# A change to a kernel

A Trainium2 kernel in raw Bass. Each change is traced through the code before it is run; then its result is given, and at the end why.

## The inputs

From the reference program:

~~~python
D_MODEL = 1024
BATCH = 1
SEQ = 1024
DEPTH = 1
CHUNK = 64
POOL_WIDTH = 512
POOL_WINDOWS = (2, 4, 8, 16)
POOL_GROUPS = len(POOL_WINDOWS)
POOL_GROUP_DIM = POOL_WIDTH // POOL_GROUPS
HEAD_DIM = 64
N_Q_HEADS = 8
N_KV_HEADS = 2
GQA_GROUP = N_Q_HEADS // N_KV_HEADS
WINDOW = 128
WINDOW_CHUNKS = WINDOW // CHUNK
ROPE_THETA = 500000.0
ROT_DIM = HEAD_DIM // 4
Q_WIDTH = N_Q_HEADS * HEAD_DIM
KV_WIDTH = N_KV_HEADS * HEAD_DIM
IN_WIDTH = POOL_WIDTH + Q_WIDTH + 2 * KV_WIDTH + 2 * D_MODEL
SPLITS = (POOL_WIDTH,
          POOL_WIDTH + Q_WIDTH,
          POOL_WIDTH + Q_WIDTH + KV_WIDTH,
          POOL_WIDTH + Q_WIDTH + 2 * KV_WIDTH,
          POOL_WIDTH + Q_WIDTH + 2 * KV_WIDTH + D_MODEL)
PEER_HEADS = 8
PEER_QDIM = 256
PEER_HALF = PEER_QDIM // 2
N_KEYS = 128
N_EXPERTS = N_KEYS * N_KEYS
PEER_TOPK = 16
PEER_BLOCK = 128
EPS = 1e-6
kernel_name = "chunk_causal_pool_swa_peer_hybrid"
_drawn_inputs = setup_inputs
def setup_inputs(seed: int = 0) -> dict:
    key = jax.random.key(seed)
    ks = jax.random.split(key, 17)
    f32 = jnp.float32
    n = lambda k, shape: jax.random.normal(k, shape, f32)
    return {
        "x": n(ks[0], (BATCH, SEQ, D_MODEL)),
        "g_mix": 1.0 + 0.02 * n(ks[1], (DEPTH, D_MODEL)),
        "w_in": n(ks[2], (DEPTH, D_MODEL, IN_WIDTH)) * D_MODEL ** -0.5,
        "w_pool_grp": n(ks[3], (DEPTH, POOL_GROUPS, POOL_GROUP_DIM, POOL_GROUP_DIM)) * POOL_GROUP_DIM ** -0.5,
        "pool_scale": 1.0 + 0.02 * n(ks[4], (DEPTH, POOL_WIDTH)),
        "attn_sinks": 0.5 * n(ks[5], (DEPTH, N_Q_HEADS)),
        "w_branch_pool": n(ks[6], (DEPTH, POOL_WIDTH, D_MODEL)) * POOL_WIDTH ** -0.5,
        "w_branch_attn": n(ks[7], (DEPTH, Q_WIDTH, D_MODEL)) * Q_WIDTH ** -0.5,
        "w_out": n(ks[8], (DEPTH, D_MODEL, D_MODEL)) * D_MODEL ** -0.5,
        "g_ffn": 1.0 + 0.02 * n(ks[9], (DEPTH, D_MODEL)),
        "w_peer_q": n(ks[10], (DEPTH, D_MODEL, PEER_HEADS * PEER_QDIM)) * D_MODEL ** -0.5,
        "peer_keys_1": n(ks[11], (DEPTH, N_KEYS, PEER_HALF)) * PEER_HALF ** -0.5,
        "peer_keys_2": n(ks[12], (DEPTH, N_KEYS, PEER_HALF)) * PEER_HALF ** -0.5,
        "expert_down": n(ks[13], (DEPTH, N_EXPERTS, D_MODEL)) * D_MODEL ** -0.5,
        "expert_up": n(ks[14], (DEPTH, N_EXPERTS, D_MODEL)) * PEER_HEADS ** -0.5,
        "g_final": 1.0 + 0.02 * n(ks[15], (D_MODEL,)),
    }
def setup_inputs(seed=0):
    import zlib
    import numpy as np
    out = dict(_drawn_inputs(seed))
    spreads = {}
    factors = {'g_mix': 2.83, 'pool_scale': 9.47, 'attn_sinks': 64.0, 'g_final': 23.536, 'g_ffn': 22.391}
    for name, (base, spread) in spreads.items():
        noise = np.random.default_rng([zlib.crc32(name.encode()), seed]).standard_normal(out[name].shape)
        drawn = base * np.exp(spread * noise) if base else spread * noise
        out[name] = __import__('jax').numpy.asarray(drawn.astype(out[name].dtype))
    for name, factor in factors.items():
        out[name] = (out[name] * factor).astype(out[name].dtype)
    return out
~~~

## The kernel

This version passes the check below. Parts that the changes do not touch are left out, as marked.

~~~python
from contextlib import ExitStack
import concourse.bass as bass
from concourse import mybir
import numpy as np
P = 128
D = 1024
KD = D // P
T = 1024
TG = 512
NG = T // TG
TT = TG // P
NBLK = T // P
POOL_W = 512
NPOOL = 4
PAD = 16
NH = 8
HD = 64
CH = 64
WK = CH + P
PH = 8
NK = 128
TOPK = 16
NSEL = PH * TOPK
NEXP = NK * NK
EPS = 1e-6
STAGES = 2
NEG_BIG = -3.4028234e38
# ... lines 28 to 34 stand in the diff
U32 = mybir.dt.uint32
I32 = mybir.dt.int32
# ... lines 37 to 40 left out
SLOT_MERGE = 10
# ... lines 42 to 44 left out
C_IDENT = 0
# ... lines 46 to 48 left out
C_IOTA = C_MASK + 4 * WK
NCONST = C_IOTA + P
V_GMIX, V_GFFN, V_PSCALE = 0, KD, 2 * KD
V_SINK = V_PSCALE + NPOOL
# ... lines 53 to 58 stand in the diff
    for j in range(4):
        jobs += [("q", j)]
        if j:
            jobs += [("rot", j)]
    jobs += [("grp", 0), ("rot", 4)] + [("grp", j) for j in range(1, NPOOL)]
    jobs += [("sc", 0, i) for i in range(4)]
    for t in range(TT):
# ... lines 66 to 74 stand in the diff
    for h in range(PH):
        for i in range(2):
            if h + 1 < PH:
                jobs += [("pq", h + 1, i)]
            jobs += [("ss", h, i)]
# ... lines 80 to 86 left out
def mixer(nc, io, scr):
    with ExitStack() as ctx:
        def sb(name, shape, dt=F32):
            return ctx.enter_context(nc.sbuf_tensor(name, shape, dt))
        def sem(name):
            return ctx.enter_context(nc.semaphore(name))
# ... lines 93 to 116 left out
        sg = sb("sg", [P, 2, 2, TG])
        smask = sb("smask", [P, 4, NK])
        small = sb("small", [P, 72])
        vtop = sb("vtop", [P, 2, 2, TOPK])
        itop = sb("itop", [P, 2, TT, TOPK], U32)
        itopf = sb("itopf", [P, 2, TT, TOPK])
        cand = sb("cand", [P, 2, TOPK, TOPK])
        cmask = sb("cmask", [P, 2, TOPK * TOPK])
        ctop = sb("ctop", [P, TT, TOPK], U32)
# ... lines 126 to 128 left out
        vals = sb("vals", [P, 2, TT, TOPK])
        gsm = sb("gsm", [P, 2, TT])
        eidx = sb("eidx", [P, TT, NSEL], I32)
        gate = sb("gate", [P, TT, NSEL])
        dots = sb("m_dots", [P, NMIX, NSEL])
        idx = sb("m_idx", [P, NMIX, NSEL], I32)
        mT = h[:].rearrange("p t d -> p (t d)").rearrange("p (k n) -> p k n", k=KD)
        qd = ypT
        s12 = pooled[:].rearrange("p a n -> p (a n)").rearrange("p (h i t c) -> p h i t c", h=2, i=2, t=TT)
# ... lines 138 to 161 left out
        m_ready = sem("m_ready")
        exp_ready = sem("exp_ready")
# ... lines 164 to 169 stand in the diff
        x2_out = sem("x2_out")
# ... lines 171 to 182 left out
        h2_in = [sem(f"m_h2_in{i}") for i in range(NMIX)]
        idx_copied = sem("m_idx_copied")
        down_in = [sem(f"m_down_in{i}") for i in range(TT)]
        dot_done = sem("m_dot_done")
        gffn_in = sem("gffn_in")
        act_ready = sem("m_act_ready")
        act_out = sem("m_act_out")
# ... lines 190 to 195 stand in the diff
            frees["xT2", k] = (hT_ready, KD + k + 1, 2 * KD)
        for j in range(NPOOL):
            frees["p", j] = (p_ready, j + 1, NPOOL)
            frees["grp", j] = (yp_ready, j + 1, NPOOL)
            frees["q", j] = (raw_ready, j + 2, 5)
# ... lines 201 to 204 left out
        for t in range(TT):
            for i in range(4):
                frees["sc", t, i] = (exp_ready, 9 * t + 2 * i + 2, 9 * TT)
                frees["pT", t, i] = (prT_ready, 4 * t + i + 1, 4 * TT)
            frees["pv", t] = (ya_ready, t + 1, TT)
            frees["yaT", t] = (yaT_ready, t + 1, TT)
# ... lines 211 to 218 stand in the diff
                frees["pq", hd, i] = (qd_ready, 2 * hd + i + 1, 2 * PH)
                frees["ss", hd, i] = (ss_ready, 2 * hd + i + 1, 2 * PH)
        by_number = {n: job for job, n in JOBS.items()}
        def bank(*job):
            return banks[JOBS[job] % NBANK]
        def wait_job(eng, g, *job):
            eng.wait_ge(job_full, (g + 1) * NJ + JOBS[job] + 1)
        block = ctx.enter_context(nc.Block())
        @block.sync
        def _(sp):
            for dst, src in ((const, io["const"]), (vecs, io["vecs"]), (keys, io["keys"]),
                             (wgrp, io["wgrp"]), (gffn, io["gffn"])):
                sp.dma_start(dst[:], src).then_inc(consts_in, 16)
# ... lines 232 to 234 left out
            for g in range(NG):
                if g == 0:
                    load_group(0)
                for s in range(NSLOT):
# ... lines 239 to 244 left out
                    if g and s == SLOT_OUT + KD - 1:
                        sp.wait_ge(dot_done, NSEL)
# ... lines 247 to 280 left out
        def _(pe):
            pe.sem_inc(job_full, NJ)
            pe.wait_ge(consts_in, 16 * 5)
            for g in range(NG):
# ... lines 285 to 293 left out
                def product(out, w, act, ks):
                    for i, k in enumerate(ks):
                        ins = nc.tensor.matmul(out[:], w[:, k * P:(k + 1) * P], act[:, i],
                                               start=i == 0, stop=i == len(ks) - 1)
                    ins.then_inc(job_full, 1)
                def project(job, s, act=hT, ks=range(KD)):
                    out = begin(*job)
                    w = weights(s)
                    product(out, w, act, ks)
                def turn(job, src):
                    out = begin(*job)
                    for i, a in enumerate(src):
                        ins = nc.tensor.transpose(out[:, i * P:(i + 1) * P], a, ident)
# ... lines 307 to 316 left out
                for t in range(TT):
                    for k in range(KD):
                        ins = nc.tensor.matmul(out[:, t * P:(t + 1) * P], hT[:, k, t * P:(t + 1) * P],
# ... lines 320 to 339 left out
                def scores(t):
# ... lines 341 to 347 left out
                    for i in range(4):
                        out = begin("sc", t, i)
                        nc.tensor.matmul(out[:, 0:2 * WK], const[:, C_ROWS:C_ROWS + P], mask, start=True, stop=False)
                        for e in range(2):
                            ins = nc.tensor.matmul(out[:, e * WK:(e + 1) * WK], qz[:, 2 * i + e, t * P:(t + 1) * P],
                                                   kT[:, t * P:t * P + WK], start=False, stop=e == 1)
                        ins.then_inc(job_full, 1)
                scores(0)
                for t in range(TT):
                    for i in range(4):
                        pe.wait_ge(exp_ready, g * 9 * TT + 9 * t + 2 * i + 2)
# ... lines 359 to 364 stand in the diff
                        pe.wait_ge(v_ready, g + 1)
                    for hd in range(NH):
                        kv = slice(hd // 4 * HD, (hd // 4 + 1) * HD)
                        nc.tensor.matmul(out[:, hd * HD:(hd + 1) * HD], prT[:, 2 * hd], v[:, t, kv], start=True, stop=False)
                        ins = nc.tensor.matmul(out[:, hd * HD:(hd + 1) * HD], prT[:, 2 * hd + 1], v[:, t + 1, kv],
                                               start=False, stop=True)
                    ins.then_inc(job_full, 1)
                    pe.wait_ge(ya_ready, g * TT + t + 1)
# ... lines 373 to 380 stand in the diff
                        pe.wait_ge(yaT_ready, g * TT + TT)
                    product(begin("bp", m), w, ypT, range(4))
                    product(begin("ba", m), w, yaT, range(4, 8))
                wo = [weights(SLOT_OUT + k) for k in range(KD)]
                pe.wait_ge(merged, g * KD + KD)
                for t in range(TT):
                    for n in range(2):
                        out = begin("xo", t, n)
                        for k in range(KD):
                            ins = nc.tensor.matmul(out[:], mT[:, k, t * P:(t + 1) * P], wo[k][:, n * 512:(n + 1) * 512],
                                                   start=k == 0, stop=k == KD - 1)
                        ins.then_inc(job_full, 1)
# ... lines 393 to 398 left out
                for hd in range(PH):
                    for i in range(2):
# ... lines 401 to 404 left out
                        for t in range(TT):
                            ins = nc.tensor.matmul(out[:, t * P:(t + 1) * P], qd[:, (2 * hd + i) % 4, t * P:(t + 1) * P],
                                                   keys[:, i], start=True, stop=True)
                        ins.then_inc(job_full, 1)
                pe.wait_ge(ss_ready, g * 2 * PH + 2 * PH)
                pe.wait_ge(qd_ready, g * 2 * PH + 2 * PH)
                pe.sem_inc(job_full, NJ - len(JOBS))
        @block.scalar
        def _(act):
            act.wait_ge(consts_in, 16 * 5)
            def norm(g, n):
# ... lines 416 to 421 left out
                    for t in range(TT):
                        ins = nc.scalar.activation(h[:, t], x[:, t], ACT.Square, accum_out=ssq[:, t:t + 1])
# ... lines 424 to 438 left out
            for g in range(NG):
# ... lines 440 to 445 left out
                for j in range(NPOOL):
                    wait_job(act, g, "p", j)
                    nc.scalar.activation(pT[:, j, PAD:], bank("p", j)[:], ACT.Copy).then_inc(p_ready, 1)
                def keep_raw(i, *job):
# ... lines 450 to 452 left out
                    nc.scalar.activation(raw[:, i % 2], bank(*job)[:], ACT.Copy).then_inc(raw_ready, 1)
                keep_raw(0, "k")
                wait_job(act, g, "v")
                nc.scalar.activation(v[:, 1:1 + TT].rearrange("p t c -> p (t c)"), bank("v")[:], ACT.Copy).then_inc(v_ready, 1)
# ... lines 457 to 462 left out
                def expon(t):
# ... lines 464 to 467 left out
                    for hd in range(NH):
                        src = bank("sc", t, hd // 2)[:, hd % 2 * WK:(hd % 2 + 1) * WK]
                        nc.scalar.activation(pr[:, hd, CH:], src, ACT.Exp, bias=negm[:, hd:hd + 1], scale=HD ** -0.5,
                                             accum_out=rs[:, hd:hd + 1]).then_inc(exp_ready, 1)
# ... lines 472 to 486 stand in the diff
                    n = 2 * hd + i
# ... lines 488 to 490 left out
                    nc.scalar.activation(qd[:, n % 4], bank("pq", hd, i)[:], ACT.Copy).then_inc(qd_ready, 1)
                def gate_exp(hd):
                    act.wait_ge(garg_ready, g * PH + hd + 1)
                    nc.scalar.activation(vals[:, hd % 2], vals[:, hd % 2], ACT.Exp).then_inc(gexp_ready, 1)
                keep_q(0, 0)
                keep_q(0, 1)
                for hd in range(PH):
                    if hd == HOIST and g + 1 < NG:
                        norm(g + 1, 0)
                    for i in range(2):
# ... lines 501 to 505 left out
                        nc.scalar.activation(s12[:, hd % 2, i].rearrange("p t c -> p (t c)"), bank("ss", hd, i)[:],
                                             ACT.Copy).then_inc(ss_ready, 1)
# ... lines 508 to 513 left out
                if g:
                    for b in range(NMIX):
                        act.wait_ge(dot_done, (b + 1) * NSEL)
                        nc.scalar.activation(dots[:, b], dots[:, b], ACT.Gelu_apprx_tanh).then_inc(act_ready, 1)
        @block.gpsimd
        def _(pool):
# ... lines 520 to 526 left out
            def gather_rows(first, end):
                for c in range(first, end):
                    if c >= TT:
                        pool.wait_ge(dot_done, c - TT + 1)
                    b, k = divmod(c, NSEL)
                    nc.gpsimd.indirect_dma_start(rows_of[b][:, c % TT], None, io["down"], bass.IndirectOffsetOnAxis(
                        idx[:, b, k:k + 1], 0)).then_inc(down_in[c % TT], 16)
            for g in range(NG):
                def link(ins):
                    own[0] += 1
                    ins.then_inc(pool_own, 1)
# ... lines 538 to 541 left out
                for j in range(NPOOL):
                    pool.wait_ge(p_ready, g * NPOOL + j + 1)
                    src, lo = pT[:, j], 0
                    for i in range(j + 1):
# ... lines 546 to 548 left out
                        src = dst
# ... lines 550 to 552 left out
                    nc.gpsimd.tensor_tensor(pooled[:, j], src[:, PAD:], pT[:, j, PAD:], ALU.subtract).then_inc(pooled_ready, 1)
                    pool.wait_ge(pooled_ready, g * NPOOL + j + 1)
                if g:
                    nc.gpsimd.tensor_copy(idx[:], eidx[:, 0:NMIX]).then_inc(idx_copied, 1)
                    pool.wait_ge(idx_copied, 1)
# ... lines 558 to 564 stand in the diff
                    pool.wait_ge(h_ready, g * 2 * TT + TT + t + 1)
                    pool.wait_ge(x2_out, 16 * (g * TT + TT))
                    nc.gpsimd.tensor_tensor(x[:, t], h[:, t], gffn[:], ALU.mult).then_inc(h2_ready, 1)
                if g + 1 < NG:
                    wait_job(pool, g, "pv", TT - 1)
                    nc.gpsimd.tensor_copy(pT[:, :, 0:PAD], pT[:, :, TG:TG + PAD]).then_inc(carried, 1)
                    nc.gpsimd.tensor_copy(kT[:, 0:CH], kT[:, TG:TG + CH]).then_inc(carried, 1)
# ... lines 572 to 579 stand in the diff
                        hit = hits[i].rearrange("p (t k) j -> p t k j", t=TT)
                        link(nc.gpsimd.tensor_tensor(hit, hit, itopf[:, i].unsqueeze(2)
                                                     .to_broadcast([P, TT, TOPK, TOPK]), ALU.mult))
                        for n in (8, 4, 2, 1):
                            dst = hit[:, :, :, 0:n] if n > 1 else sel[:, i, :, cols].unsqueeze(3)
                            link(nc.gpsimd.tensor_tensor(dst, hit[:, :, :, 0:n], hit[:, :, :, n:2 * n], ALU.add))
                    scaled = hits[0].rearrange("p n j -> p (n j)")[:, 0:TT * TOPK].rearrange("p (t k) -> p t k", t=TT)
                    link(nc.gpsimd.tensor_scalar(scaled, sel[:, 0, :, cols], float(NK), None, ALU.mult))
# ... lines 588 to 593 stand in the diff
                    pool.dma_start(scr[name][of].rearrange("t p n -> p t n"), src).then_inc(choice_out, 16)
        @block.vector
        def _(dve):
            dve.wait_ge(consts_in, 16 * 5)
            own = [0]
            for g in range(NG):
                def link(ins):
                    own[0] += 1
                    ins.then_inc(dve_own, 1)
                    dve.wait_ge(dve_own, own[0])
                def mark(ins):
                    own[0] += 1
                    ins.then_inc(dve_own, 1)
                def linked():
                    dve.wait_ge(dve_own, own[0])
                def norm(g, n):
                    dve.wait_ge(ssq_ready, 2 * g + n + 1)
                    nc.vector.tensor_scalar(var, ssq, 1.0 / D, EPS, ALU.mult, ALU.add).then_inc(var_ready, 1)
# ... lines 612 to 616 left out
                    nc.vector.tensor_tensor(rinv, rinv, tmp, ALU.mult).then_inc(rinv_ready, 1)
                if g == 0:
                    norm(0, 0)
                def some_dots(n):
                    for c in range(dots_made[0], dots_made[0] + n if g else 0):
                        b, k = divmod(c, NSEL)
                        dve.wait_ge(down_in[c % TT], 16 * (c // TT + 1))
                        if k == 0:
                            dve.wait_ge(h2_in[b], 16)
                        row = rows_of[b][:, c % TT]
                        nc.vector.tensor_tensor_reduce(out=row, in0=row, in1=h2_of[b], scale=1.0, scalar=0.0, op0=ALU.mult,
                                                       op1=ALU.add, accum_out=dots[:, b, k:k + 1]).then_inc(dot_done, 1)
                    dots_made[0] += n if g else 0
                dots_made = [0]
# ... lines 631 to 637 left out
                for i in range(5):
# ... lines 639 to 641 left out
                    link(nc.vector.tensor_tensor(rot[:, 1], bank("rot", i)[:], rope[:, R_SIN:R_SIN + TG], ALU.mult))
                    if i == 0:
                        nc.vector.tensor_tensor(kT[:, CH:], rot[:, 0], rot[:, 1], ALU.add).then_inc(roped, 1)
                    else:
# ... lines 646 to 653 stand in the diff
                        wait_job(dve, g, "sc", t, i)
                        mark(nc.vector.tensor_reduce(mx[:, 2 * i:2 * i + 2],
                                                     bank("sc", t, i)[:, 0:2 * WK].rearrange("p (e c) -> p e c", e=2),
# ... lines 657 to 660 left out
                    link(nc.vector.scalar_tensor_tensor(out=mx, in0=mx, scalar=HD ** -0.5, in1=sink, op0=ALU.mult, op1=ALU.max))
                    mark(nc.vector.tensor_scalar(negm, mx, -1.0, None, ALU.mult))
                    nc.vector.tensor_tensor(sarg, sink, mx, ALU.subtract).then_inc(m_ready, 1)
# ... lines 664 to 670 stand in the diff
                                              bank("pT", t, i)[:]).then_inc(prT_ready, 1)
                    dve.wait_ge(exp_ready, g * 9 * TT + 9 * t + 9)
                    link(nc.vector.tensor_tensor(den, rs, es, ALU.add))
                    link(nc.vector.reciprocal(den, den))
                    wait_job(dve, g, "pv", t)
# ... lines 676 to 682 stand in the diff
                        dve.wait_ge(sig_ready, g * 2 * KD + 2 * m + 1 + i)
# ... lines 684 to 690 stand in the diff
                    for n in range(2):
                        wait_job(dve, g, "xo", t, n)
                        part = x[:, t, n * 512:(n + 1) * 512]
                        nc.vector.tensor_tensor(part, part, bank("xo", t, n)[:], ALU.add).then_inc(x2_ready, 1)
# ... lines 695 to 704 stand in the diff
                            mark(op(scores, masked, values, places))
                            done[c] = own[0]
                    done = [0] * len(chains)
                    step(lambda s, m, v, p: nc.vector.max(v[:, 0:8], s), True)
                    step(lambda s, m, v, p: nc.vector.match_replace(m, v[:, 0:8], s, NEG_BIG), False)
                    step(lambda s, m, v, p: nc.vector.max(v[:, 8:16], m), False)
                    step(lambda s, m, v, p: nc.vector.max_index(p[:, 0:8], v[:, 0:8], s), True)
                    step(lambda s, m, v, p: nc.vector.max_index(p[:, 8:16], v[:, 8:16], m), False)
                    linked()
                iota = const[:, C_IOTA:C_IOTA + TOPK]
                dve.wait_ge(pooled_ready, (g + 1) * NPOOL)
                def norm_gates(hd):
                    dve.wait_ge(gexp_ready, g * PH + hd + 1)
                    cols = slice(hd * TOPK, (hd + 1) * TOPK)
                    link(nc.vector.tensor_reduce(gsm[:, 1], vals[:, hd % 2], AX.X, ALU.add))
                    link(nc.vector.reciprocal(gsm[:, 1], gsm[:, 1]))
# ... lines 721 to 742 stand in the diff
                    linked()
                    if g * PH + hd:
                        dve.wait_ge(chosen, g * PH + hd)
                    mark(nc.vector.tensor_copy(itopf[:], itop[:]))
# ... lines 747 to 750 left out
                    dve.sem_inc(garg_ready, 1)
                    for i in range(2):
                        nc.vector.tensor_tensor(hits[i], cijf[:, i].rearrange("p t k -> p (t k)").unsqueeze(2)
                                                .to_broadcast([P, TT * TOPK, TOPK]),
                                                iota.unsqueeze(1).to_broadcast([P, TT * TOPK, TOPK]),
                                                ALU.is_equal).then_inc(hit_ready, 1)
# ... lines 757 to 763 left out
TC = 32
NTC = TG // TC
NB1 = NBLK // 2
# ... lines 767 to 772 stand in the diff
    assert NTC // 2 == PH
    with ExitStack() as ctx:
        def sb(name, shape, dt=F32):
            return ctx.enter_context(nc.sbuf_tensor(name, shape, dt))
        def sem(name):
            return ctx.enter_context(nc.semaphore(name))
        const = sb("t_const", [P, NCONST])
        rows = sb("t_rows", [P, 3, TT, NSEL])
        cols = sb("t_cols", [P, 3, TG])
        hot = sb("hot", [P, ROH, 2, 4, P])
        out = sb("t_out", [P, 2, NQ, QT, TC])
        banks = [ctx.enter_context(nc.psum_tensor(f"tbank{i}", [P, 512], F32)) for i in range(ROH)]
        h2 = sb("t_h2", [P, NB, D])
        idx_all, idx = sb("idx_all", [P, NB, NSEL], I32), sb("t_idx", [P, NB, TOPK], I32)
        down = sb("down", [P, RD, D])
        dots, act_all = sb("t_dots", [P, NB, TOPK]), sb("act_all", [P, NB, NSEL])
# ... lines 789 to 794 stand in the diff
        sp_waits = sem("t_sp_waits")
        chunk_free = [sem(f"chunk_free{i}") for i in range(2)]
        idx_in, h2_in = sem("t_idx_in"), sem("t_h2_in")
        idx_copied = sem("t_idx_copied")
        down_in = [sem(f"t_down_in{i}") for i in range(RD)]
        dot_done = sem("t_dot_done")
        gelu_done = sem("gelu_done")
        act_out = sem("t_act_out")
        pool_waits = sem("t_pool_waits")
        block = ctx.enter_context(nc.Block())
        iota = const[:, C_IOTA:C_IOTA + P]
        @block.sync
        def _(sp):
            sp.dma_start(const[:], io["const"]).then_inc(rows_in, 16)
            for i, name in enumerate(("sel1", "sel2", "gate")):
                sp.dma_start(rows[:, i], scr[name][TT:2 * TT].rearrange("t p n -> p t n")).then_inc(rows_in, 16)
            sp.dma_start(idx_all[:], scr["eidx"][NMIX:NB1].rearrange("t p n -> p t n")).then_inc(idx_in, 16)
            sp.dma_start(h2[:], scr["h2"][NMIX:NB1].rearrange("t p n -> p t n")).then_inc(h2_in, 16)
            with sp.Fori(0, NTC // 2) as m:
                for i in range(2):
                    sp.wait_ge(quad_kept, QUADS * m + (i + 1) * QUADS // 2 + ROH)
                    sp.sem_inc(sp_waits, 1)
                    dst = scr["table"][:, :, bass.ds(2 * m + i, 1)].rearrange("q p a c -> p q (a c)")
                    sp.dma_start(dst, out[:, i].rearrange("p q e t -> p q (e t)")).then_inc(chunk_out[i], 16)
                for i in range(2):
                    sp.wait_ge(chunk_out[i], 16 * (m + 1))
                    sp.sem_inc(chunk_free[i], 1)
            sp.wait_ge(gelu_done, NB * PH + NB)
            sp.dma_start(scr["act"][NMIX:NB1].rearrange("t p n -> p t n"), act_all[:]).then_inc(act_out, 16)
            sp.wait_ge(act_out, 16)
# ... lines 825 to 844 stand in the diff
            pe.wait_ge(rows_in, 64)
            for i in range(3):
                for t in range(TT):
                    ins = nc.tensor.transpose(tbank[i][:, t * P:(t + 1) * P], rows[:, i, t], const[:, C_IDENT:C_IDENT + P])
# ... lines 849 to 855 stand in the diff
                                               hot[:, u % ROH, 0, t], start=True, stop=True)
                    ins.then_inc(quad_done, 1)
        @block.scalar
        def _(act):
            act.sem_inc(quad_kept, ROH)
            for i in range(3):
                act.wait_ge(turned, i + 1)
                nc.scalar.activation(cols[:, i], tbank[i][:], ACT.Copy).then_inc(cols_ready, 1)
            with act.Fori(0, NTC // 2) as m:
                for u in range(QUADS):
# ... lines 866 to 868 left out
                    act.wait_ge(quad_done, QUADS * m + u + 1 + ROH)
                    nc.scalar.activation(out[:, i].rearrange("p q e t -> p t (q e)")[:, t:t + 4],
                                         banks[u % ROH][:].rearrange("p (t i) -> p t i", t=4), ACT.Copy).then_inc(quad_kept, 1)
                    for b in range(NB):
                        if u == (QUADS * (b + 1) - 1) // NB:
                            act.wait_ge(dot_done, NDOT * m + TOPK * (b + 1) + NDOT)
# ... lines 875 to 877 left out
        def _(dve):
            for i in range(2):
                dve.sem_inc(chunk_free[i], 1)
            dve.sem_inc(dot_done, NDOT)
            dve.sem_inc(gelu_done, NB)
            dve.wait_ge(cols_ready, 3)
            dve.wait_ge(h2_in, 16)
# ... lines 885 to 898 stand in the diff
                            dve.wait_ge(gelu_done, NB * m + b + 1)
                        dve.wait_ge(down_in[n % RD], 16 * (NDOT // RD * m + n // RD + 1))
                        row = down[:, n % RD]
                        nc.vector.tensor_tensor_reduce(out=row, in0=row, in1=h2[:, b], scale=1.0, scalar=0.0, op0=ALU.mult,
                                                       op1=ALU.add, accum_out=dots[:, b, k:k + 1]).then_inc(dot_done, 1)
# ... lines 904 to 907 left out
def experts(nc, io, scr):
    NPAIR = 2 * NSTEP
    with ExitStack() as ctx:
        def sb(name, shape, dt=F32):
            return ctx.enter_context(nc.sbuf_tensor(name, shape, dt))
        def sem(name):
            return ctx.enter_context(nc.semaphore(name))
# ... lines 915 to 933 left out
        idx_copied = sem("idx_copied")
        pool_waits, sp_waits = sem("pool_waits"), sem("sp_waits")
# ... lines 936 to 1023 left out
        def _(pool):
# ... lines 1025 to 1046 left out
            def one(b, last):
                for n, h, r, p, more, more2 in pairs(b, last):
# ... lines 1049 to 1061 left out
                    cols = slice((h - 1) % PH * TOPK, ((h - 1) % PH + 1) * TOPK)
# ... lines 1063 to 1072 left out
        def _(pe):
            pe.sem_inc(y_ready, 2 * TT)
            def product(out, terms, done):
                for i, (a_hi, a_lo, b_hi, b_lo) in enumerate(terms):
                    nc.tensor.matmul(out, a_hi, b_hi, start=i == 0, stop=False)
                    nc.tensor.matmul(out, a_hi, b_lo, start=False, stop=False)
                    ins = nc.tensor.matmul(out, a_lo, b_hi, start=False, stop=i == len(terms) - 1)
# ... lines 1080 to 1086 left out
            def up_product(p, r, t):
# ... lines 1088 to 1090 left out
                for i in range(2):
                    pe.wait_ge(y_added, 2 * TT * p + 2 * t + i + 1)
                    ts, ds = slice(t * P, (t + 1) * P), slice(i * 512, (i + 1) * 512)
# ... lines 1094 to 1229 left out
        def sem(name):
            return ctx.enter_context(nc.semaphore(name))
# ... lines 1232 to 1293 left out
def slots_of(w_in, w_branch_pool, w_branch_attn, w_out, w_peer_q):
# ... lines 1295 to 1297 left out
    pool, q, k, v, gp, ga = np.split(w_in, np.cumsum([POOL_W, NH * HD, P, P, D]), axis=1)
# ... lines 1299 to 1356 left out
~~~

## The check

Each version is built for the chip and then run in the instruction-level simulator with its race detector on. The run must end, and the outputs must be finite and agree with the reference within bounds. A version can fail by a data race, a semaphore race, a deadlock, NaN or inf, wrong values, a read of memory that it has not written, or a refusal by the build. The simulator fills memory that was never written with NaN and refuses most reads of bytes that still belong to an earlier tile.

## Change 1, to the kernel above

~~~diff
--- before.py
+++ after.py
@@ -28,7 +28,12 @@
 NBANK = 8
 RING = 8
 NMIX = 2
-DOTS_XO = 28
+DOTS_HEAD = 9
+DOTS_ROPE = 0
+DOTS_TILE = 4
+DOTS_MERGE = 12
+DOTS_XO = 21
+DOTS_NORM = 16
 HOIST = 6
 F32 = mybir.dt.float32
 F32R = mybir.dt.float32r
@@ -53,6 +58,7 @@
 NVEC = V_SINK + NH
 R_COS, R_SIN, R_CNT = 0, TG, 2 * TG
 NROPE = R_CNT + NPOOL * PAD
+EARLY = [("gp", 0), ("ga", 0), ("gp", 1), ("ga", 1)]
 def mixer_jobs():
     jobs = [("xT", k) for k in range(KD)]
     jobs += [("p", j) for j in range(NPOOL)] + [("k",), ("v",), ("rot", 0)]
@@ -66,9 +72,10 @@
         jobs += [("pT", t, i) for i in range(4)]
         if t + 1 < TT:
             jobs += [("sc", t + 1, i) for i in range(4)]
+        jobs += [EARLY[t]]
         jobs += [("pv", t), ("yaT", t)]
     for m in range(KD):
-        jobs += [("gp", m), ("ga", m), ("bp", m), ("ba", m)]
+        jobs += [j for j in (("gp", m), ("ga", m)) if j not in EARLY] + [("bp", m), ("ba", m)]
     jobs += [("xo", t, n) for t in range(TT) for n in range(2)]
     jobs += [("xT2", k) for k in range(KD)]
     jobs += [("pq", 0, 0), ("pq", 0, 1)]
@@ -164,6 +171,7 @@
         prT_ready = sem("prT_ready")
         ya_ready = sem("ya_ready")
         yaT_ready = sem("yaT_ready")
+        early_kept = sem("early_kept")
         sig_ready = sem("sig_ready")
         merged = sem("merged")
         x2_ready = sem("x2_ready")
@@ -190,6 +198,9 @@
         carried = sem("carried")
         dve_own = sem("dve_own")
         pool_own = sem("pool_own")
+        def rows_by_head(hd):
+            first = NSEL + TT + DOTS_XO + DOTS_NORM
+            return min(NMIX * NSEL, first + DOTS_HEAD * (hd + 1))
         frees = {}
         for k in range(KD):
             frees["xT", k] = (hT_ready, k + 1, 2 * KD)
@@ -211,8 +222,8 @@
             for n in range(2):
                 frees["xo", t, n] = (x2_ready, 2 * t + n + 1, 2 * TT)
         for m in range(KD):
-            frees["gp", m] = (sig_ready, 2 * m + 1, 2 * KD)
-            frees["ga", m] = (sig_ready, 2 * m + 2, 2 * KD)
+            for i, name in enumerate(("gp", "ga")):
+                frees[name, m] = (sig_ready, 2 * m + 1 + i, 2 * KD) if m > 1 else (early_kept, 2 * m + 1 + i, TT)
             frees["bp", m] = frees["ba", m] = (merged, m + 1, KD)
         for hd in range(PH):
             for i in range(2):
@@ -359,6 +370,7 @@
                         turn(("pT", t, i), [pr[:, 2 * i + e // 2, (e % 2) * P:(e % 2 + 1) * P] for e in range(4)])
                     if t + 1 < TT:
                         scores(t + 1)
+                    project(EARLY[t], SLOT_MERGE + 3 * (t // 2) + t % 2)
                     out = begin("pv", t)
                     pe.wait_ge(prT_ready, g * 4 * TT + 4 * t + 4)
                     if t == 0:
@@ -373,8 +385,9 @@
                     turn(("yaT", t), [ya[:, j * P:(j + 1) * P] for j in range(4)])
                 for m in range(KD):
                     s = SLOT_MERGE + 3 * m
-                    project(("gp", m), s)
-                    project(("ga", m), s + 1)
+                    if m > 1:
+                        project(("gp", m), s)
+                        project(("ga", m), s + 1)
                     w = weights(s + 2)
                     if m == 0:
                         pe.wait_ge(yp_ready, g * NPOOL + NPOOL)
@@ -472,15 +485,23 @@
                     nc.scalar.activation(es, sarg, ACT.Exp).then_inc(exp_ready, 1)
                 for t in range(TT):
                     expon(t)
+                    if g and t == 0:
+                        act.wait_ge(merged, g * KD)
+                    wait_job(act, g, *EARLY[t])
+                    nc.scalar.activation(sg[:, t // 2, t % 2], bank(*EARLY[t])[:], ACT.Copy).then_inc(early_kept, 1)
                     wait_job(act, g, "yaT", t)
                     nc.scalar.activation(yaT[:, :, t * P:(t + 1) * P],
                                          bank("yaT", t)[:].rearrange("p (j c) -> p j c", j=4), ACT.Copy).then_inc(yaT_ready, 1)
                 for m in range(KD):
                     if m >= 2:
                         act.wait_ge(merged, g * KD + m - 1)
+                    else:
+                        act.wait_ge(early_kept, g * TT + 2 * m + 2)
                     for i, n in enumerate(("gp", "ga")):
-                        wait_job(act, g, n, m)
-                        nc.scalar.activation(sg[:, m % 2, i], bank(n, m)[:], ACT.Sigmoid).then_inc(sig_ready, 1)
+                        src = sg[:, m, i] if m < 2 else bank(n, m)[:]
+                        if m >= 2:
+                            wait_job(act, g, n, m)
+                        nc.scalar.activation(sg[:, m % 2, i], src, ACT.Sigmoid).then_inc(sig_ready, 1)
                 norm(g, 1)
                 norm_turned(g, 1)
                 def keep_q(hd, i):
@@ -558,7 +579,7 @@
                     pool.wait_ge(h_ready, g * 2 * TT + TT)
                     gather_rows(0, NSEL)
                     wait_job(pool, g, "sc", TT - 1, 3)
-                    gather_rows(NSEL, NSEL + TT + DOTS_XO)
+                    gather_rows(NSEL, NSEL + TT + DOTS_XO + DOTS_NORM)
                 if g:
                     pool.wait_ge(gffn_in, 16)
                 for t in range(TT):
@@ -572,8 +593,7 @@
                     nc.gpsimd.tensor_copy(v[:, 0], v[:, TT]).then_inc(carried, 1)
                 for hd in range(PH):
                     if g:
-                        rows = NSEL - TT - DOTS_XO
-                        gather_rows(NSEL + TT + DOTS_XO + hd * rows // PH, NSEL + TT + DOTS_XO + (hd + 1) * rows // PH)
+                        gather_rows(rows_by_head(hd - 1), rows_by_head(hd))
                     cols = slice(hd * TOPK, (hd + 1) * TOPK)
                     for i in range(2):
                         pool.wait_ge(hit_ready, g * 2 * PH + 2 * hd + i + 1)
@@ -588,6 +608,8 @@
                     link(nc.gpsimd.tensor_tensor(scaled, scaled, sel[:, 1, :, cols], ALU.add))
                     nc.gpsimd.tensor_copy(eidx[:, :, cols], scaled).then_inc(chosen, 1)
                     pool.wait_ge(chosen, g * PH + hd + 1)
+                if g:
+                    gather_rows(rows_by_head(PH - 1), NMIX * NSEL)
                 pool.wait_ge(topk_done, g * PH + PH)
                 of = slice(g * TT, (g + 1) * TT)
                 for name, src in (("sel1", sel[:, 0]), ("sel2", sel[:, 1]), ("eidx", eidx[:]), ("gate", gate[:])):
@@ -646,8 +668,8 @@
                         mark(nc.vector.tensor_tensor(qz[0:HD, i - 1], rot[0:HD, 0], rot[0:HD, 1], ALU.add))
                         nc.vector.tensor_tensor(qz[HD:P, i + 3], rot[HD:P, 0], rot[HD:P, 1], ALU.add).then_inc(roped, 1)
                     dve.wait_ge(roped, g * 5 + i + 1)
-                    if i in (2, 3):
-                        some_dots(4)
+                    if i >= 2:
+                        some_dots(DOTS_ROPE)
                 sink = vecs[:, V_SINK:V_SINK + NH]
                 def maxima(t):
                     for i in range(4):
@@ -664,7 +686,7 @@
                     dve.wait_ge(m_ready, g * TT + t + 1)
                 for t in range(TT):
                     maxima(t)
-                    some_dots(4)
+                    some_dots(DOTS_TILE)
                     for i in range(4):
                         wait_job(dve, g, "pT", t, i)
                         nc.vector.tensor_copy(prT[:, 4 * i:4 * i + 4].rearrange("p a c -> p (a c)"),
@@ -676,7 +698,7 @@
                     nc.vector.tensor_tensor(ya[:].rearrange("p (a c) -> p a c", a=NH),
                                             bank("pv", t)[:].rearrange("p (a c) -> p a c", a=NH),
                                             den.unsqueeze(2).to_broadcast([P, NH, HD]), ALU.mult).then_inc(ya_ready, 1)
-                    some_dots(4)
+                    some_dots(DOTS_TILE)
                 for m in range(KD):
                     for i, n in enumerate(("bp", "ba")):
                         wait_job(dve, g, n, m)
@@ -684,7 +706,7 @@
                         mark(nc.vector.tensor_tensor(sg[:, m % 2, i], bank(n, m)[:], sg[:, m % 2, i], ALU.mult))
                     linked()
                     nc.vector.tensor_tensor(mT[:, m], sg[:, m % 2, 0], sg[:, m % 2, 1], ALU.add).then_inc(merged, 1)
-                    some_dots(12 if m < KD - 1 else NSEL - dots_made[0])
+                    some_dots(DOTS_MERGE if m < KD - 1 else NSEL - dots_made[0])
                 if g:
                     dve.wait_ge(x_in, 16 * (NG + 1))
                 for t in range(TT):
@@ -695,10 +717,10 @@
                         if t * 2 + n < 2 * TT - 1:
                             some_dots(DOTS_XO // (2 * TT - 1))
                 norm(g, 1)
-                def top16(chains, fill=True):
+                def top16(hd, chains):
                     def step(op, first):
-                        if not first and fill and g:
-                            some_dots(min(1, NMIX * NSEL - dots_made[0]))
+                        if g and not first:
+                            some_dots(min(1, rows_by_head(hd) - TT - dots_made[0]))
                         for c, (scores, masked, values, places) in enumerate(chains):
                             if not first:
                                 dve.wait_ge(dve_own, done[c])
@@ -721,22 +743,27 @@
                     nc.vector.tensor_tensor(gate[:, :, cols], vals[:, hd % 2], gsm[:, 1].unsqueeze(2).to_broadcast([P, TT, TOPK]),
                                             ALU.mult).then_inc(topk_done, 1)
                     dve.wait_ge(topk_done, g * PH + hd + 1)
+                some_dots(DOTS_NORM)
                 if g:
                     dve.wait_ge(choice_out, 64 * g)
                 for hd in range(PH):
                     if hd == HOIST and g + 1 < NG:
                         norm(g + 1, 0)
                     dve.wait_ge(ss_ready, g * 2 * PH + 2 * hd + 2)
-                    for ts in ((0, 1), (2, 3)):
-                        top16([(s12[:, hd % 2, i, t], smask[:, 2 * (t % 2) + i], vtop[:, t % 2, i], itop[:, i, t])
-                               for t in ts for i in range(2)])
+                    def halves(ts):
+                        return [(s12[:, hd % 2, i, t], smask[:, 2 * (t % 2) + i], vtop[:, t % 2, i], itop[:, i, t])
+                                for t in ts for i in range(2)]
+                    def pair_sums(ts):
                         for t in ts:
                             a, b = vtop[:, t % 2, 0], vtop[:, t % 2, 1]
                             mark(nc.vector.tensor_tensor(cand[:, t % 2], a.unsqueeze(2).to_broadcast([P, TOPK, TOPK]),
                                                          b.unsqueeze(1).to_broadcast([P, TOPK, TOPK]), ALU.add))
                         linked()
-                        top16([(cand[:, t % 2].rearrange("p a b -> p (a b)"), cmask[:, t % 2], vals[:, hd % 2, t], ctop[:, t])
-                               for t in ts])
+                        return [(cand[:, t % 2].rearrange("p a b -> p (a b)"), cmask[:, t % 2], vals[:, hd % 2, t], ctop[:, t])
+                                for t in ts]
+                    top16(hd, halves((0, 1)))
+                    top16(hd, pair_sums((0, 1)) + halves((2, 3)))
+                    top16(hd, pair_sums((2, 3)))
                     mark(nc.vector.tensor_scalar(cij[:, 0], ctop[:], 4, None, ALU.logical_shift_right))
                     mark(nc.vector.tensor_scalar(cij[:, 1], ctop[:], TOPK - 1, None, ALU.bitwise_and))
                     mark(nc.vector.tensor_copy(gsm[:, 0], vals[:, hd % 2, :, 0]))
@@ -767,6 +794,7 @@
 def gate_table(nc, io, scr):
     QUADS = 2 * TC // 4
     ROH = 4
+    LAG = 3
     NB = NB1 - NMIX
     RD = 8
     NDOT = NB * TOPK
@@ -789,6 +817,7 @@
         tbank = [ctx.enter_context(nc.psum_tensor(f"tturn{i}", [P, TG], F32)) for i in range(3)]
         rows_in, turned, cols_ready = sem("rows_in"), sem("turned"), sem("cols_ready")
         hot_ready = sem("hot_ready")
+        hot_weighed = sem("hot_weighed")
         quad_done = sem("quad_done")
         quad_kept = sem("quad_kept")
         chunk_out = [sem(f"chunk_out{i}") for i in range(2)]
@@ -825,20 +854,28 @@
         @block.gpsimd
         def _(pool):
             pool.wait_ge(idx_in, 16)
+            pool.wait_ge(cols_ready, 3)
             with pool.Fori(0, PH) as m:
-                for i in range(NB):
-                    pool.wait_ge(dot_done, NDOT * m + TOPK * (i + 1))
-                    pool.sem_inc(pool_waits, 1)
-                    nc.gpsimd.tensor_copy(idx[:, i], idx_all[:, i, bass.ds(m * TOPK, TOPK)]).then_inc(idx_copied, 1)
-                    for k in range(TOPK):
-                        n = i * TOPK + k
+                for u in range(QUADS + LAG):
+                    for n in range(NDOT * u // QUADS, min(NDOT, NDOT * (u + 1) // QUADS)):
+                        i, k = divmod(n, TOPK)
                         if k == 0:
+                            pool.wait_ge(dot_done, NDOT * m + TOPK * (i + 1))
+                            pool.sem_inc(pool_waits, 1)
+                            nc.gpsimd.tensor_copy(idx[:, i], idx_all[:, i, bass.ds(m * TOPK, TOPK)]).then_inc(idx_copied, 1)
                             pool.wait_ge(idx_copied, NB * m + i + 1)
-                        if k % 4 == 0:
-                            pool.wait_ge(dot_done, NDOT * m + n + 4 + NDOT - RD)
+                        if n % 2 == 0:
+                            pool.wait_ge(dot_done, NDOT * m + n + 2 + NDOT - RD)
                             pool.sem_inc(pool_waits, 1)
                         nc.gpsimd.indirect_dma_start(down[:, n % RD], None, io["down"], bass.IndirectOffsetOnAxis(
                             idx[:, i, k:k + 1], 0)).then_inc(down_in[n % RD], 16)
+                    if u >= LAG:
+                        v = u - LAG
+                        pool.wait_ge(hot_ready, QUADS * m + v + 1)
+                        pool.sem_inc(pool_waits, 1)
+                        of = cols[:, 2, bass.ds(m * 2 * TC + 4 * v, 4)]
+                        nc.gpsimd.tensor_tensor(hot[:, v % ROH, 0], hot[:, v % ROH, 0], of.unsqueeze(2).to_broadcast([P, 4, P]),
+                                                ALU.mult).then_inc(hot_weighed, 1)
         @block.tensor
         def _(pe):
             pe.sem_inc(quad_done, ROH)
@@ -849,7 +886,7 @@
                 ins.then_inc(turned, 1)
             with pe.Fori(0, NTC // 2) as m:
                 for u in range(QUADS):
-                    pe.wait_ge(hot_ready, 2 * (QUADS * m + u + 1))
+                    pe.wait_ge(hot_weighed, QUADS * m + u + 1)
                     pe.wait_ge(quad_kept, QUADS * m + u + 1)
                     for t in range(4):
                         ins = nc.tensor.matmul(banks[u % ROH][:, t * P:(t + 1) * P], hot[:, u % ROH, 1, t],
@@ -885,14 +922,9 @@
             with dve.Fori(0, NTC // 2) as m:
                 for u in range(QUADS):
                     dve.wait_ge(quad_done, QUADS * m + u + 1)
-                    second = cols[:, 1, bass.ds(m * 2 * TC + 4 * u, 4)]
-                    nc.vector.tensor_tensor(hot[:, u % ROH, 1], iota.unsqueeze(1).to_broadcast([P, 4, P]),
-                                            second.unsqueeze(2).to_broadcast([P, 4, P]), ALU.is_equal).then_inc(hot_ready, 1)
-                    for t in range(4):
-                        tok = m * 2 * TC + 4 * u + t
-                        first, gate = (cols[:, i, bass.ds(tok, 1)] for i in (0, 2))
-                        ins = nc.vector.tensor_scalar(hot[:, u % ROH, 0, t], iota, first, gate, ALU.is_equal, ALU.mult)
-                    ins.then_inc(hot_ready, 1)
+                    of = cols[:, 0:2, bass.ds(m * 2 * TC + 4 * u, 4)]
+                    nc.vector.tensor_tensor(hot[:, u % ROH], iota.unsqueeze(1).unsqueeze(1).to_broadcast([P, 2, 4, P]),
+                                            of.unsqueeze(3).to_broadcast([P, 2, 4, P]), ALU.is_equal).then_inc(hot_ready, 1)
                     for n in range(NDOT * u // QUADS, NDOT * (u + 1) // QUADS):
                         b, k = n // TOPK, n % TOPK
                         if k == 0:
~~~

### Trace

1. Hunks in diff order.
- Constants: DOTS_XO 28→21, new ROPE 0, TILE 4, MERGE 12, NORM 16, HEAD 9.
- EARLY moves jobs gp0, ga0, gp1, ga1 into the tile loop; the job count is unchanged.
- New semaphore `early_kept`, new `rows_by_head`, `frees` for m<2.
- PE: `project(EARLY[t], ...)` after scores. ACT: Copy into sg, then in-place Sigmoid.
- Pool: gather to 169, per-head gathers, a tail gather.
- DVE: dot counts, three `top16` calls per head instead of four.
- gate_table: LAG, `hot_weighed`, Pool weighs `hot[..., 0]`, one 4-D `is_equal` on DVE.

2. Does PE order equal job order? Jobs: pT(t), sc(t+1), EARLY[t], pv, yaT. PE: turn pT, `scores(t + 1)`, `project(EARLY[t]...)`, pv, yaT. In the merge, m<2 has only bp, ba in both; later m has gp, ga, bp, ba. `job_full` counts therefore still name the right job.

3. Banks: number sc0=0..3, pT0=4..7, sc1=8..11, E0=12, pv0=13, yaT0=14, pT1=15..18, sc2=19..22, E1=23, ..., pT3=37..40, E3=41, pv3=42, yaT3=43, bp0=44, ba0=45, bp1=46, ba1=47, gp2=48, ga2=49. Job n needs n-8 freed. E0 needs pT0,0, which DVE copies once `maxima(0)` and its dots are done. sc2,1 (20) needs E0 copied; ACT did this before expon(1). E1 needs pT1,0. ga2 needs E3: `early_kept` g*4+4. gp3 (52) needs merged of m=0, fed by Sigmoid m=0, whose source is sg, not a bank. No cycle. The values 2m+1+i give 1,2,3,4, matching the copy order.

4. Does ACT block itself? After expon(t) it waits for EARLY[t]. PE before it needs pT(t), from expon(t), and sc(t+1), whose bank predecessors are exponentials of tile t or earlier evacuations. Closed.

5. sg hazards. Copies write sg[:,0,0], [0,1], [1,0], [1,1]. In g=1 `act.wait_ge(merged, g * KD)` means 8 merges done, so the old reads are finished. Sigmoid m=0 waits early_kept g*4+2, m=1 waits g*4+4, covering ACT read-after-write. Sigmoid m=2 overwrites sg[:,0] after merged g*8+1. Could sg be an alias of `hits` (that definition is left out)? Even then, PE reaches E0 of g=1 only after the grp jobs, which consume pooled data that Pool makes after head 7 of g=0.

6. Weight slots: 10, 11, 13, 14, matching SLOT_MERGE+3m+i. All sit in the ring with slot 12 (residues 2,3,5,6 and 4). SP's reuse waits are in left-out lines; job counts are monotone, so a name-based wait still holds. hT is not rewritten until xT2.

7. Dots in g=1. Tiles: 8*4=32; merges 7*12=84, giving 116; the last takes 12, giving 128. Pool's first 128 gathers and SP's `dot_done, NSEL` are satisfied there. XO: 7 times 3 =21, giving 149. NORM: 165. Pool gathers to 128+4+21+16=169; c=168 waits dot_done 165. Does DVE need Pool before those 16? norm(g,1) depends on ACT's ssq, `pooled_ready` is already past, and the dots stand before `choice_out`. Closed. Pool then computes h2 later than before, but DVE's norm is not waiting for it.

8. Heads. Each top16 has three non-first steps, so 9 per head. Cap for head 0: 178-4-165=9, ending at 174. Pool gathers 169..177 in head 0; c=177 waits 174. Head 3 ends at 201 with 205 gathered; head 7 ends at 237 with 241 gathered. The cap never goes negative. Pool then gathers 241..255, needing up to 252 dots. Who makes dots 238..256? The printed lines show no final drain. Old count: 128+28=156, then 12 per head gives 252, yet ACT waits for `(b + 1) * NSEL`=256. A passing kernel must therefore drain 4 dots in left-out lines, plainly by remaining count or some form unseen. With a remaining-count drain the 19 complete: 4 rows are present, then Pool feeds the rest after `chosen` of head 7. Pool waits `topk_done` only after that gather, so either order on DVE works.

9. The mixed top16. `pair_sums((0, 1))` reads vtop, then `linked()`, and only then do the halves (2,3) overwrite vtop. smask has four distinct rows; cand/cmask belong to the other chains. `pair_sums((2, 3))` runs after the second top16's `linked()`. `done` has len(chains)=6 entries. In step 4, first=True carries no wait, yet v[0:8] was waited for in step 2, and step 5 waits for the later marks. itop, vals and ctop addresses per t are unchanged.

10. gate_table gathers. NB=2, NDOT=32, two per u for u=0..15, none for 16..18. n=8 waits dot_done 32m+34; less the 32 preset, 32m+2 dots: dots 0 and 1 done, and the pair n=8,9 reuses slots 0,1. n=30 needs 32m+24, releasing slots of 22,23. idx[:,1] is rewritten at u=8 after 32(m-1)+32 dots. Each `down_in` has one gather in flight.

11. Cycle between DVE, Pool, PE? DVE u=4 needs quad 0 (preset 4), hence weigh v=0, done at Pool u=3 after gathers 6,7, which need 32m dots in total (n=6: 32m+32 less 32). DVE u=4's dots 8,9 come from Pool u=4. Last: Pool u=18 weighs v=15; DVE's next m at u=3 needs quad 15, before Pool's next u=0 matters for nothing but dots 0,1. DVE u=0 of the next trip needs Pool's new gathers 0,1, which need 32m-6 dots and follow weigh 15, whose hot_ready came from DVE u=15 earlier. Gelu waits at u=7 and 15 need DVE dots 16 and 32; ACT then finishes before DVE's reuse. Closed.

12. hot ordering and values. DVE rewrites slot u%4 after quad u-4 is complete. Pool waits `hot_ready` QUADS*m+v+1, multiplies in place, and PE waits `hot_weighed`, which transitively covers hot[...,1]. cols 0 and 1 go to halves 0 and 1 as before; gate is cols 2. Pool gained `cols_ready` 3. 1*gate and 0*gate equal the old values.

13. Operand legality. Output [P,2,4,P]; inputs have three free dims. The passing Pool `hit` multiply already has [P,TT,TOPK,TOPK] with a middle broadcast. Pool touches only SBUF here. The Trainium skill gives GPSIMD no PSUM access, and none is asked.

14. Every traced wait closes. The riskiest new access is Pool's in-place weighing of `hot`, closed by `pool.wait_ge(hot_ready, QUADS * m + v + 1)` and PE's `hot_weighed` wait. The remaining uncertainty is the unseen DVE drain and slot reuse. The forecast is that it passes.

Verdict before the run: it passes the check (chance of passing: 82 in 100).

### Result

The version passed the check.

## Why change 1 passed

A near version deadlocked:

~~~text
DeadlockException: Deadlock detected!
simulate(): machine quiescent with 13 timeline(s) still parked — deadlock:
  Core 0: DVE waits for PL, PL waits for DVE.
  The program has branches, so an instruction said to be still to come may never run.
  Core 0: DVE is stuck at I-7554 (TensorCopy, kernel.py:758): chosen (Sem142) is 13 and must be >= 14. PL I-4555 (TensorCopy, kernel.py:596) would add 1, but comes 17 instructions after I-4523, where PL is stuck; 2 more instructions would add to it.
  Core 0: PL is stuck at I-4523 (RegisterMove, just before kernel.py:540): m_dot_done (Sem152) is 228 and must be >= 229. DVE I-19260 (ISA, kernel.py:634) would add 1, but 
~~~

From that version to this one (the hunks that bear on the fault; 8 others are left out):

~~~diff
--- before.py
+++ after.py
@@ -29,5 +29,5 @@
 RING = 8
 NMIX = 2
-FILL = 1
+DOTS_HEAD = 9
 DOTS_ROPE = 0
 DOTS_TILE = 4
@@ -198,5 +201,5 @@
         def rows_by_head(hd):
             first = NSEL + TT + DOTS_XO + DOTS_NORM
-            return first + (NMIX * NSEL - first) * (hd + 1) // PH
+            return min(NMIX * NSEL, first + DOTS_HEAD * (hd + 1))
         frees = {}
         for k in range(KD):
@@ -596,4 +609,6 @@
                     nc.gpsimd.tensor_copy(eidx[:, :, cols], scaled).then_inc(chosen, 1)
                     pool.wait_ge(chosen, g * PH + hd + 1)
+                if g:
+                    gather_rows(rows_by_head(PH - 1), NMIX * NSEL)
                 pool.wait_ge(topk_done, g * PH + PH)
                 of = slice(g * TT, (g + 1) * TT)
@@ -706,5 +721,5 @@
                     def step(op, first):
                         if g and not first:
-                            some_dots(min(FILL, rows_by_head(hd) - TT - dots_made[0]))
+                            some_dots(min(1, rows_by_head(hd) - TT - dots_made[0]))
                         for c, (scores, masked, values, places) in enumerate(chains):
                             if not first:
~~~

The tightest place is the loop between Pool's row gathers and DVE's dots in the second group. Slot reuse makes Pool run `pool.wait_ge(dot_done, c - TT + 1)`, while DVE in each head runs `dve.wait_ge(chosen, g * PH + hd)`.

Three `top16` calls with three non-first steps each make at most 9 dots per head, starting from 165.

The near version still split the remaining 87 rows evenly over heads: `first + (NMIX * NSEL - first) * (hd + 1) // PH`, with first = 169. Its head 5 ends at row 234. Row 232 needs 229 dots. DVE in head 6 had made 165 + 7*9 = 228 and waited for `chosen` 14, which Pool gives only after head 5. The message prints exactly 228 against 229 and 13 against 14.

In this version `min(NMIX * NSEL, first + DOTS_HEAD * (hd + 1))` gives 9 rows per head. Head 5 ends at row 223 and needs 219 dots, which DVE makes by the end of its own head 5. The 15 left-over rows move behind the last `chosen`, in `gather_rows(rows_by_head(PH - 1), NMIX * NSEL)`. The kernel before the change was balanced: 96 rows over eight heads is 12, and four `top16` calls made 12. The rule comes from the code's waits and the message.

The trace in hindsight. Step 8 decided it: head 0 ends at 174 dots and row 177 needs 174, head 3 has 201 against 205 rows, head 7 has 237 against 241. Those numbers recount correctly, as do the bank numbers of step 3 and the gather counts of step 10. 

Step 8 did not set its counts against DVE's `chosen` wait, the other half of the cycle the near version met, and step 14 ranked the `hot` weighing as riskiest instead. Step 6 (ring reuse by SP), the alias question in step 5 and the final dot drain in step 8 rested on left-out lines. The pass settles those doubts for the simulator; nothing about the chip is shown.

To carry over. When merging steps lowers how many work items a consumer takes per round, recount the producer's per-round quota against the consumer's total at the point where it waits for that producer, and place the remainder after the last such wait.
